# A change to a kernel

A Trainium2 kernel in raw Bass. Each change is traced through the code before it is run; then its result is given, and at the end why.

## The inputs

From the reference program:

~~~python
D_MODEL = 1024
BATCH = 1
SEQ = 256
DEPTH = 1
D_MIX = D_MODEL
D_CONV = D_MIX // 2
CONV_GROUPS = 8
D_GLA = D_MIX - D_CONV
GLA_HEADS = 4
HEAD_V = D_GLA // GLA_HEADS
HEAD_K = HEAD_V // 2
D_GLA_K = GLA_HEADS * HEAD_K
GATE_RANK = 16
GATE_NORMALIZER = 16.0
CHUNK = 64
D_FF = 2816
CONV_WIDTH = 3
EPS = 1e-6
SPLIT_SIZES = (D_CONV, D_CONV, D_CONV,
               D_GLA_K, D_GLA_K, D_GLA, D_GLA,
               GATE_RANK, GATE_RANK)
D_IN = sum(SPLIT_SIZES)
DEPTH_2 = 2
HEAD_DIM = 64
N_HEADS_TOTAL = D_MODEL // HEAD_DIM
N_HEADS_FOX = N_HEADS_TOTAL // 2
N_HEADS_SB = N_HEADS_TOTAL - N_HEADS_FOX
N_HEADS_SWA = N_HEADS_TOTAL
N_KV_SWA = max(1, N_HEADS_SWA // 8)
WINDOW = 128
Q_BLOCK = 128
ROPE_THETA = 500000.0
ROPE_DIM = HEAD_DIM // 4
D_FF_2 = ((8 * D_MODEL // 3 + 127) // 128) * 128
N_EXPERTS = 8
TOP_K = 2
D_FF_EXPERT = 7 * D_MODEL // 2
D_PLE = 256
LN_EPS = 1e-5
N_EVEN = (DEPTH_2 + 1) // 2
N_ODD = DEPTH_2 // 2
DEEPNORM_ALPHA = (2.0 * DEPTH_2) ** 0.25
def setup_inputs(seed=0):
    out = dict(first_inputs(seed))
    for name, value in second_inputs(seed + 1).items():
        if name != "x":
            out[name + "_2"] = value
    return out
def setup_inputs(seed=0):
    import zlib
    import numpy as np
    out = dict(_drawn_inputs(seed))
    spreads = {}
    factors = {'gate_bias_fwd': 3.655, 'gate_bias_bwd': 3.135, 'c_sinks_2': 7.821, 'router_b_2': 6.476}
    for name, (base, spread) in spreads.items():
        noise = np.random.default_rng([zlib.crc32(name.encode()), seed]).standard_normal(out[name].shape)
        drawn = base * np.exp(spread * noise) if base else spread * noise
        out[name] = jnp.asarray(drawn.astype(out[name].dtype))
    for name, factor in factors.items():
        out[name] = (out[name] * factor).astype(out[name].dtype)
    return out
~~~

## The kernel

This version passes the check below. Parts that the changes do not touch are left out, as marked.

~~~python
from contextlib import ExitStack
import concourse.bass as bass
from concourse import mybir
ALU = mybir.AluOpType
ACT = mybir.ActivationFunctionType
F32 = mybir.dt.float32
F32R = mybir.dt.float32r
I32 = mybir.dt.int32
BF16 = mybir.dt.bfloat16
U32 = mybir.dt.uint32
AX_X = mybir.AxisListType.X
P = 128
SEQ, D = 256, 1024
NT = SEQ // P
KD = D // P
NB = 512
RING = 4
CHUNK = 2048
D_HALF = 512
# ... lines 20 to 27 stand in the diff
RMS_EPS, LN_EPS = 1e-6, 1e-5
DH = 64
N_AB = 8
# ... lines 31 to 47 left out
N_STREAM = ["w_in", "w_out", "w_up", "w_down", "ab_in", "ab_out", "ffn_up", "ffn_down", "ple0", "qkv", "c_out",
            "moe", "ple1"]
def weight_plan(w):
# ... lines 51 to 53 left out
    def project(m, k, n):
        return [wide(m, k, n0, min(NB, n - n0)) for n0 in range(0, n, NB)]
# ... lines 56 to 77 left out
def build(nc, a, out, upto="end"):
    weights = dict(
        w_in=a["w_in"][0], w_out=a["w_out"][0], w_up=a["w_up"][0], w_down=a["w_down"][0],
# ... lines 81 to 89 left out
    phase, chunk0 = {}, {}
    c = b = 0
    for name, blocks in plan:
        phase[name], chunk0[name] = [], c
# ... lines 94 to 98 left out
    LOOPS = {"w_up": (5, NB), "ffn_up": (5, NB)}
    with ExitStack() as ctx:
# ... lines 101 to 114 left out
        def layout(first, *specs):
            made = []
            for name, shape, dt in specs:
                made.append(at(name, shape, dt, first))
                first += nbytes(shape)
            return made
        sems = {}
        def S(name):
            if name not in sems:
                sems[name] = ctx.enter_context(nc.semaphore(name))
            return sems[name]
# ... lines 126 to 128 left out
        x = sb("x", [P, NT, D])
        at_y = free[0]
        y = sb("y", [P, NT, D])
        gain = sb("gain", [P, 2, D])
        ident = sb("ident", [P, P])
# ... lines 134 to 147 left out
        route_u = sb("route_u", [P, NT, 8], U32)
        route_i = sb("route_i", [P, 4], I32)
        at_xt = free[0]
# ... lines 151 to 160 stand in the diff
        (kout, st, lrt) = layout(
            o_logd, ("kout", [P, NT, NB], F32),
            ("st", [P, 2, 2, 2 * NT, P], F32),
            ("lrt", [2 * RANK + 1, SEQ], F32))
        (state,) = layout(o_logd + 5 * nbytes([P, 4, SEQ]), ("state", [P, 4, 4, HEAD_V], F32))
        (ht_hi, ht_lo, ug, uv, cw, cw_rows) = layout(
            at_phase, ("ht_hi", [P, KF, SEQ], F32R), ("ht_lo", [P, KF, SEQ], F32R), ("ug", [P, 4, SEQ], F32),
            ("uv", [P, 4, SEQ], F32), ("cw", [P, 3, 2 * KF], F32), ("cw_rows", [2 * KF, 3, P], F32))
        (ks_t, qs_t, ka_t, qa_t, vs, va, s_all, stick, pt, mask_fox, mask_sb, keep_sb, neg_head, lf, fbias, cq, smx) = layout(
# ... lines 170 to 175 left out
        gate_hi, gate_lo = (layout(at_y + t * nbytes([P, D]), (f"gate_{n}", [N_AB, SCW], F32R))[0] for t, n in enumerate(("hi", "lo")))
        (s_first,) = layout(at_xt, ("s_first", [P, N_AB, SCW], F32))
        (p2, qk2, pt2, mask_swa, kdup, rope, rtmp, smx2, sink, s_more) = layout(
# ... lines 179 to 182 left out
        (pn, ppt_hi, ppt_lo) = layout(
            TOP - 3 * nbytes([P, NT, D_PLE]), ("pn", [P, NT, D_PLE], F32), ("ppt_hi", [P, 2, SEQ], F32R),
            ("ppt_lo", [P, 2, SEQ], F32R))
        (busy_first,) = layout(at_phase, ("busy_first", [P, NB], BF16))
        (sig, p_out) = layout(at_phase, ("sig", [P, 2, NT, NB], F32), ("p_out", [P, NT, D], F32))
        (xn_hi, xn_lo, xg_hi, xg_lo, mh_hi, mh_lo, mg, mh, rw, rw_hi, rw_lo) = layout(
            at_phase, ("xn_hi", [P, NT, D], F32R), ("xn_lo", [P, NT, D], F32R), ("xg_hi", [P, KD, P], F32R),
# ... lines 190 to 192 left out
        (ys_hi, ys_lo, sel, selt, gslot) = layout(
            at_xt, ("ys_hi", [P, D], F32R), ("ys_lo", [P, D], F32R), ("sel", [P, NT, P], F32R),
# ... lines 195 to 198 left out
        scr = psum[:, 4:8, :]
# ... lines 200 to 206 left out
        def acc_tall(s, nc_):
            return psum[:, 2 * s:2 * s + -(-nc_ // 2), :].rearrange("p b (f n) -> p (b f) n", n=SEQ)
# ... lines 209 to 216 left out
        def split_loop(eng, name, body, me=None, unroll=False):
            bl = phase[name]
            if name in LOOPS and not unroll:
                trips, _ = LOOPS[name]
# ... lines 221 to 234 left out
        def wait_used(eng, c, r=0):
            eng.wait_ge(S("w_used"), RING + c + RING * r)
        def wait_evacuated(eng, bb, r=0):
            eng.wait_ge(S(f"acc_free{bb % 2}"), bb // 2 + 2 + r)
# ... lines 239 to 245 left out
        def _(sp):
# ... lines 247 to 292 left out
        def kv_place(g, c_):
            order = [[(0, 0), (1, 0), (0, 2), (1, 2), (2, 2), (3, 2)], [(0, 1), (1, 1), (2, 3), (3, 3), (2, 1), (3, 1)]]
            i = order[c_ % 2].index((g, c_))
            return scr[:, 2 * (c_ % 2) + i // 4, (i % 4) * P:(i % 4 + 1) * P]
        gains = [("norm_mix_pre", 0), ("norm_mix_post", 0), ("norm_ffn_pre", 0), ("norm_ffn_post", 0),
# ... lines 298 to 300 left out
        def _(pool):
            def one(ins):
                pool.drain()
            def gain_row(i):
                if i >= 2:
                    pool.wait_ge(S("gain_used"), i - 1)
                g, l = gains[i]
                pool.dma_start(gain[:, i % 2, :], a[g][l:l + 1, :].broadcast_to([P, D]))\
                    .then_inc(S(f"gain_landed{i % 2}"), 16)
# ... lines 310 to 323 stand in the diff
            pool.memset(q_half[:], 0.0).then_inc(S("q_half_zero"), 1)
            for t, v in ((ones, 1.0), (tri_incl, 1.0), (tri_excl, 1.0), (neg_from, -1.0), (neg_ones, -1.0),
                         (tri_fwd, DECAY), (tri_bwd, DECAY)):
# ... lines 327 to 329 left out
            one(None)
            for src, r, cc in (("gate_up_fwd", 0, 0), ("gate_up_bwd", RANK, N_GK)):
                pool.dma_start(gate_w[r:r + RANK, cc:cc + N_GK], a[src][0]).then_inc(S("gate_w_landed"), 16)
            for src, cc in (("gate_bias_fwd", 0), ("gate_bias_bwd", N_GK)):
                pool.dma_start(gate_w[2 * RANK:2 * RANK + 1, cc:cc + N_GK], a[src]).then_inc(S("gate_w_landed"), 16)
            keep(tri_incl[:], [[1, P]], 0, -1)
            keep(tri_excl[:], [[1, P]], -1, -1)
            keep(neg_from[:], [[-1, P]], 0, 1)
            keep(tri_fwd[:], [[1, P]], 0, -1)
            keep(tri_bwd[:], [[-1, P]], 0, 1)
# ... lines 340 to 366 stand in the diff
                pool.dma_start(pn[:], a["p_2"][0, 0].rearrange("(t p) n -> p t n", p=P)).then_inc(S("p_landed"), 16)
            gain_row(2)
            if "w_up" in live:
                gain_row(3)
            if "ab_in" in live:
                for i in (4, 5):
                    gain_row(i)
# ... lines 374 to 378 left out
                one(None)
# ... lines 380 to 388 left out
            if "ffn_up" in live:
                for i in (6, 7):
                    gain_row(i)
            if "qkv" in live:
                pool.wait_ge(S("p_t"), 1)
                pool.dma_start(pn[:], a["p_2"][1, 0].rearrange("(t p) n -> p t n", p=P)).then_inc(S("p_landed"), 16)
                for i in (8, 9):
                    gain_row(i)
                pool.wait_ge(S("ple_x"), 1)
                pool.dma_start(rope[:], a["rope"].rearrange("c (t p) n -> p c t n", p=P)).then_inc(S("rope_landed"), 16)
                pool.dma_start(sink[:], a["c_sinks_2"].broadcast_to([P, N_SWA])).then_inc(S("sink_landed"), 16)
                one(pool.memset(mask_swa[:], 0.0))
# ... lines 401 to 404 left out
            if "moe" in live:
                pool.wait_ge(S("at_y"), 2)
                pool.dma_start(rw[:], a["router_w_2"][0].rearrange("(k p) e -> p k e", p=P)).then_inc(S("rw_landed"), 16)
                for i in (10, 11):
                    gain_row(i)
        @block.scalar
        def _(act):
            me = Place()
            for s in range(2):
                act.sem_inc(S(f"acc_free{s}"), 1)
            def copy(o, i, func=ACT.Copy, **kw):
                return act.activation(o, i, func, **kw)
# ... lines 417 to 420 left out
            def round_to(c, r=0):
                while me.chunk < (c if me.looping else min(c, me.cap)):
                    round_chunk(me.chunk, r, CHUNK if me.looping else width[me.chunk])
                    me.chunk += 1
# ... lines 425 to 434 stand in the diff
            def evacuate(name, dst):
                def body(blocks, r):
                    for bb, cc, n0, n, ps in blocks:
                        round_to(cc + len(ps) + 2, r)
                        wait_used(act, cc + len(ps), r)
                        for t in range(NT):
                            i = copy(dst[:, t, sl(ncol(name, n0, r), n)], acc[bb % 2][t][:, 0:n])
                        i.then_inc(S(f"acc_free{bb % 2}"), 1)
                split_loop(act, name, body, me)
            def log_sigmoid_tail(o, z):
                copy(o, z, ACT.Abs)
                act.drain()
                copy(o, o, ACT.Exp, scale=-1.0)
                act.drain()
                return copy(o, o, ACT.Ln, bias=1.0)
            def squares(name):
                for bb, cc, n0, n, ps in phase[name]:
# ... lines 452 to 460 left out
                    copy(junk[:, t, :], x[:, t, :], ACT.Square, accum_out=stat[:, 6 + t:7 + t])
                    act.drain().then_inc(S("sq_ready"), 1)
# ... lines 463 to 475 stand in the diff
            root(0)
            round_to(1)
            for j in range(2):
                turned(0, j)
            round_to(2)
# ... lines 481 to 495 stand in the diff
            copy(e2[:], cum[:], ACT.Exp, scale=-1.0).then_inc(S("gla_exp"), 1)
# ... lines 497 to 520 stand in the diff
            copy(e2[:], scr[:, :, 0:SEQ], ACT.Square).then_inc(S("o_sq"), 1)
            act.wait_ge(S("o_ms"), 1)
            copy(ss8[:, 1, :], ss8[:, 0, :], ACT.Sqrt).then_inc(S("o_root"), 1)
            act.drain()
            copy(stat[:, 12:13], stat[:, 12:13], ACT.Silu)
            act.wait_ge(S("tile0_done"), 1)
            copy(p0[:, 0, O_GO:O_GO + D_HALF], acc[go_b[0] % 2][0], ACT.Silu).then_inc(S("go_ready"), 1)
# ... lines 528 to 534 stand in the diff
                (bg, cg, n0, n, _), (bv, cv, _, _, _) = blocks
                j, nc_ = n0 // NB, n // P
                end = cv + (cv - cg)
                def middle_tap(h, u, bb):
                    for k in range(nc_):
                        ch = h * KF + 4 * j + k
                        i = copy(u[:, k, :], acc_t(bb % 2, k), scale=cw[:, 1, ch:ch + 1])
# ... lines 542 to 557 left out
            if "w_up" in live:
                squares_x(lambda t: act.wait_ge(S("x_tile"), t + 1))
                root(2)
                operand(2)
# ... lines 562 to 574 left out
            def turned_block(block_, dst, scale=1.0):
                bb, cc, _, _, ps = block_
                wait_used(act, cc + len(ps))
                copy(dst[:], acc_tall(bb % 2, 4), scale=scale).then_inc(S(f"acc_free{bb % 2}"), 1)
            def value_block(block_, dst):
                bb, cc, _, _, ps = block_
# ... lines 581 to 583 left out
                i.then_inc(S(f"acc_free{bb % 2}"), 1)
# ... lines 585 to 639 left out
            def up_gated(blocks, r):
# ... lines 641 to 646 left out
                copy(ug[:, 0:nc_, :], acc_tall(bg % 2, nc_), ACT.Silu).then_inc(S(f"acc_free{bg % 2}"), 1)
# ... lines 648 to 660 left out
            def ple(i, m, r=0):
                blocks = phase[f"ple{i}"]
                round_to(blocks[0][1] + RING, r)
                for bb, cc, n0, n, ps in blocks[0:2]:
# ... lines 665 to 667 left out
                    j.then_inc(S(f"acc_free{bb % 2}"), 1)
                operand(m)
                for q, (bb, cc, n0, n, ps) in enumerate(blocks[2:4]):
# ... lines 671 to 674 left out
                    act.drain().then_inc(S(f"acc_free{bb % 2}"), 1)
# ... lines 676 to 732 left out
            if "moe" in live:
                act.wait_ge(S("rw_landed"), 16)
                copy(rw_hi[:], rw[:]).then_inc(S("rw_hi_ready"), 1)
                operand(9)
# ... lines 737 to 756 left out
        def _(dve):
            me = Place()
            dve.sem_inc(S("lo_ready"), RING)
            TT, STT, TS = dve.tensor_tensor, dve.scalar_tensor_tensor, dve.tensor_scalar
            def split_chunk(k, r, n):
                dve.wait_ge(S("hi_ready"), k + 1 + RING * r)
                TT(w_lo[:, k % RING, 0:n], w_raw[:, k % RING, 0:n], w_hi[:, k % RING, 0:n].bitcast(F32), ALU.subtract)\
                    .then_inc(S("lo_ready"), 1)
            def round_to(c, r=0):
# ... lines 766 to 776 stand in the diff
            def row(i):
                dve.wait_ge(S(f"gain_landed{i % 2}"), 16 * (i // 2 + 1))
                return gain[:, i % 2, :]
            def inverse_root(n):
                dve.drain().then_inc(S("ms_ready"), 1)
                dve.wait_ge(S("root_ready"), n + 1)
                dve.reciprocal(stat[:, 4:6], stat[:, 2:4])
                dve.drain()
            def rms_root(n):
                TS(stat[:, 0:2], stat[:, 6:8], 1.0 / D, RMS_EPS, ALU.mult, ALU.add)
                inverse_root(n)
            def rms_before(n, i):
                dve.wait_ge(S("sq_ready"), 2 * (n + 1))
                rms_root(n)
                g = row(i)
                for t in range(NT):
                    STT(y[:, t, :], x[:, t, :], stat[:, 4 + t:5 + t], g, ALU.mult, ALU.mult)
                    dve.drain().then_inc(S("t_source"), 1)
                dve.sem_inc(S("gain_used"), 1)
            def rms_after(n, i, name, done):
                dve.wait_ge(S("sq_ready"), 2 * (n + 1))
                TT(stat[:, 6:8], stat[:, 8:10], stat[:, 10:12], ALU.add)
                dve.drain()
                rms_root(n)
                g = row(i)
                for t in range(NT):
                    for bb, _, n0, w_, _ in phase[name]:
                        k = STT(y[:, t, n0:n0 + w_], acc[bb % 2][t], stat[:, 4 + t:5 + t], g[:, n0:n0 + w_], ALU.mult, ALU.mult)
                        if t == NT - 1:
                            k.then_inc(S(f"acc_free{bb % 2}"), 1)
                    dve.drain()
                    TT(x[:, t, :], x[:, t, :], y[:, t, :], ALU.add)
                    dve.drain().then_inc(S(done), 1)
                dve.sem_inc(S("gain_used"), 1)
            def add_half(h, part):
                cols = slice(h * NB, (h + 1) * NB)
                for t in range(NT):
                    k = STT(x[:, t, cols], x[:, t, cols], ALPHA, part(t), ALU.mult, ALU.add)
# ... lines 815 to 817 left out
            def follow_add(name):
                for bb, cc, n0, n, ps in phase[name]:
# ... lines 820 to 822 left out
                    dve.sem_inc(S(f"acc_free{bb % 2}"), 1)
            def layer_norm(n, i, src=x):
# ... lines 825 to 828 left out
                TS(stat[:, 0:2], stat[:, 9:12:2], LN_EPS, None, ALU.add)
                inverse_root(n)
                g, b_ = row(i), row(i + 1)
                for t in range(NT):
                    STT(x[:, t, :], src[:, t, :], stat[:, 8 + 2 * t:9 + 2 * t], g, ALU.subtract, ALU.mult)
                    dve.drain()
                    STT(x[:, t, :], x[:, t, :], stat[:, 4 + t:5 + t], b_, ALU.mult, ALU.add)
                    dve.drain().then_inc(S("t_source"), 1)
                dve.sem_inc(S("gain_used"), 2)
            def follow(name):
                def body(blocks, r):
                    for bb, cc, n0, n, ps in blocks:
                        round_to(cc + len(ps) + 2, r)
                split_loop(dve, name, body, me)
            dve.memset(lrt[2 * RANK:2 * RANK + 1, :], 1.0).then_inc(S("lrt_ones"), 1)
            g = row(0)
            for t in range(NT):
                dve.wait_ge(S(f"x_landed{t}"), 16)
                TT(y[:, t, :], x[:, t, :], g, ALU.mult)
            dve.wait_ge(S("sq_ready"), 2)
            rms_root(0)
            for t in range(NT):
                TS(y[:, t, :], y[:, t, :], stat[:, 4 + t:5 + t], None, ALU.mult)
                dve.drain().then_inc(S("t_source"), 1)
            dve.sem_inc(S("gain_used"), 1)
            round_to(1)
            for j in range(2):
                turned(0, j)
# ... lines 857 to 863 stand in the diff
            dve.wait_ge(S("cum_t"), 1)
            cum_ps = scr[:, 0:2, :].rearrange("p b (f n) -> p (b f) n", n=SEQ)
            dve.tensor_copy(cum[:], cum_ps)
            dve.drain().then_inc(S("cum_ready"), 1)
            chunks = lambda t: t.rearrange("p f (c n) -> p f c n", n=GLA_CHUNK)
            for d, last in ((0, GLA_CHUNK - 1), (1, 0)):
                for f in (2 * d, 2 * d + 1):
                    v = chunks(cum[:])[:, f, :, :]
                    i = TT(chunks(e3[:])[:, f, :, :], v[:, :, last:last + 1].broadcast_to([P, 4, GLA_CHUNK]), v, ALU.subtract)
# ... lines 873 to 875 left out
            for d, last in ((0, GLA_CHUNK - 1), (1, 0)):
                dve.tensor_copy(dec[:, 2 * d:2 * d + 2, :], chunks(e1[:])[:, 2 * d:2 * d + 2, :, last])
            dve.drain()
            dve.wait_ge(S("qk0_ready"), 1)
            for n, (e, q) in enumerate(((e1, 0), (e2, 2), (e3, 2))):
                dve.wait_ge(S("gla_exp"), n + 1)
                for d in range(2):
# ... lines 883 to 888 stand in the diff
                dve.wait_ge(S("gla_scores"), d + 1)
                dve.copy_predicated(st[:, d].rearrange("p a b n -> p (a b) n"),
                                    tri[:].bitcast(I32).unsqueeze(1).broadcast_to([P, 8, P]),
# ... lines 892 to 897 stand in the diff
                for g in range(4):
                    src, dst = (step, step + 1) if g < 2 else (3 - step, 2 - step)
                    kv = kv_place(g, src)
                    if step == 0:
                        dve.tensor_copy(state[:, g, dst, :], kv)
                    else:
                        STT(state[:, g, dst, :], state[:, g, src, :], dec[:, g, src:src + 1], kv, ALU.mult, ALU.add)
# ... lines 905 to 910 stand in the diff
            e2h, o8 = (v[:].rearrange("p a (b n) -> p (a b) n", n=HEAD_V) for v in (e2, e3))
            dve.reduce_sum(ss8[:, 2, :], e2h, AX_X)
            dve.drain()
            TS(ss8[:, 0, :], ss8[:, 2, :], 1.0 / HEAD_V, RMS_EPS, ALU.mult, ALU.add).then_inc(S("o_ms"), 1)
            dve.wait_ge(S("o_root"), 1)
            dve.reciprocal(ss8[:, 2, :], ss8[:, 1, :])
            dve.drain()
            heads = lambda v: v.rearrange("p (b a n) -> p a b n", a=2, n=HEAD_V)
            for t in range(NT):
                TT(o8[:, 4 * t:4 * t + 4, :].rearrange("p (a b) n -> p a b n", b=2),
                   scr[:, 2 * t:2 * t + 2, 0:SEQ].rearrange("p a (b n) -> p a b n", n=HEAD_V),
                   ss8[:, 2, 4 * t:4 * t + 4].rearrange("p (a b) -> p a b", b=2).unsqueeze(3).broadcast_to([P, 2, 2, HEAD_V]),
                   ALU.mult)
# ... lines 924 to 936 stand in the diff
                (bg, cg, n0, n, _), (bv, cv, _, _, _) = blocks
                j, nc_ = n0 // NB, n // P
                def outer_taps(h, u, bb):
                    dve.wait_ge(S("tap_mid"), 2 * j + h + 1)
                    for tap in (0, 2):
                        o, s = (slice(1, SEQ), slice(0, SEQ - 1)) if tap == 0 else (slice(0, SEQ - 1), slice(1, SEQ))
                        for k in range(nc_):
                            ch = h * KF + 4 * j + k
                            STT(u[:, k, o], acc_t(bb % 2, k)[:, s], cw[:, tap, ch:ch + 1], u[:, k, o], ALU.mult, ALU.add)
                        dve.drain()
                    dve.sem_inc(S(f"acc_free{bb % 2}"), 1)
                round_to(cv + 2)
                outer_taps(0, ug, bg)
                dve.sem_inc(S("gate_conv"), 1)
# ... lines 951 to 953 left out
                TT(uv[:, 0:nc_, :], ug[:, 0:nc_, :], uv[:, 0:nc_, :], ALU.mult)
                dve.drain().then_inc(S("h_ready"), 1)
                split_h(j, j, nc_)
            def split_h(q, j, nc_):
                dve.wait_ge(S("ht_hi_ready"), q + 1)
                o = (slice(None), slice(4 * j, 4 * j + nc_))
                TT(ht_lo[o], uv[:, 0:nc_, :], ht_hi[o].bitcast(F32), ALU.subtract).then_inc(S("ht_ready"), 1)
            if "w_up" in live:
# ... lines 962 to 964 left out
                operand(2)
                split_loop(dve, "w_up", up_conv, me, unroll=True)
            if "w_down" in live:
                follow("w_down")
                rms_after(3, 3, "w_down", "t_source")
            def masked_scores(q, s_, smx_, mask):
                for h in range(8):
                    dve.wait_ge(S("at_qk"), 8 * q + h + 1)
                    TT(s_[:, h, :], scr[:, h % 4, 0:SCW], mask[:], ALU.add).then_inc(S("at_s"), 1)
# ... lines 974 to 1029 left out
            if "ab_in" in live:
# ... lines 1031 to 1040 left out
                TS(lf[0:N_AB, 0, :], acc[fa_b[0] % 2][0][0:N_AB, 0:SEQ], fbias[0:N_AB, 0:1], None, ALU.add)\
                    .then_inc(S(f"acc_free{fa_b[0] % 2}"), 1)
# ... lines 1043 to 1055 left out
                c_ = lf[0:N_AB, 3, :]
# ... lines 1057 to 1082 left out
                for t in range(NT):
# ... lines 1084 to 1086 left out
                    dve.drain().then_inc(S("t_source"), 1)
# ... lines 1088 to 1092 left out
            def up_gated(blocks, r):
# ... lines 1094 to 1099 left out
                TT(uv[:, 0:nc_, :], ug[:, 0:nc_, :], acc_tall(bv % 2, nc_), ALU.mult).then_inc(S(f"acc_free{bv % 2}"), 1)
# ... lines 1101 to 1125 left out
            if "ple0" in live:
                ple(0, 6)
                dve.sem_inc(S("ple_x"), 1)
            if "qkv" in live:
                dve.sem_inc(S("t_source"), NT)
# ... lines 1131 to 1155 left out
                dve.sem_inc(S("t_source"), NT)
# ... lines 1157 to 1174 left out
            def item(i):
                c0, r = N_BEFORE_MOE, i * R_ITEM
                for j in range(MOE_PAIRS):
# ... lines 1178 to 1184 left out
                    TT(mh[:, j % 2, :], mg[:], psum[:, 2 * (j % 2) + 1, :], ALU.mult).then_inc(S("mh_ready"), 1)
# ... lines 1186 to 1206 left out
            def lo_h(i, j):
                dve.wait_ge(S("mh_hi_ready"), MOE_PAIRS * i + j + 1)
                TT(mh_lo[:, 4 * j:4 * j + 4, :], psum[:, 6 + j % 2, :].rearrange("p (k n) -> p k n", n=P),
                   mh_hi[:, 4 * j:4 * j + 4, :].bitcast(F32), ALU.subtract).then_inc(S("mh_split"), 1)
# ... lines 1211 to 1219 left out
            if "moe" in live:
                dve.wait_ge(S("rw_hi_ready"), 1)
                TT(rw_lo[:], rw[:], rw_hi[:].bitcast(F32), ALU.subtract).then_inc(S("rw_split"), 1)
# ... lines 1223 to 1227 left out
                dve.sem_inc(S("y_added"), 2)
# ... lines 1229 to 1274 left out
                TS(route_i[:, 3:4], eidf[:, 3:4], float(N_EXP), None, ALU.add).then_inc(S("counted"), 1)
# ... lines 1276 to 1312 left out
        def _(pe):
            pe.sem_inc(S("w_used"), RING)
            mm = pe.matmul
            def rows_chunk(bl, i, hi, lo, rc=0, between=None, tiles=(0, 1), mark="w_used"):
                bb, cc, n0, n, ps = bl
                k0, nk, _ = ps[i]
                kmax = ps[-1][0] + ps[-1][1] - 1
                slot = (cc + i) % RING
                pe.wait_ge(S("lo_ready"), RING + cc + i + 1 + RING * rc)
                for kk in range(nk):
                    k = k0 + kk
                    wh = w_hi[:, slot, kk * n:(kk + 1) * n]
                    wl = w_lo[:, slot, kk * n:(kk + 1) * n]
                    for t in tiles:
                        o = acc[bb % 2][t][:, 0:n]
                        mm(o, hi(k, t), wh, start=(k == 0), stop=False)
                        mm(o, hi(k, t), wl, start=False, stop=False)
                        m = mm(o, lo(k, t), wh, start=False, stop=(k == kmax))
                    if between:
                        between(k)
                if mark:
                    m.then_inc(S(mark), 1)
            def wait_acc(bb, r=0):
                pe.wait_ge(S(f"acc_free{bb % 2}"), bb // 2 + 1 + r)
            def products(bl, r, hi, lo, r4=None, used=None):
                ra = 0 if r4 is not None else r
                rc = r if r4 is None else r4
                wait_acc(bl[0], ra)
                for i, (k0, _, _) in enumerate(bl[4]):
                    if used:
                        used(k0)
                    rows_chunk(bl, i, hi, lo, rc)
            def cols_chunk(bl, i, r=0):
                bb, cc, n0, n, ps = bl
                k0, nk, _ = ps[i]
                slot = (cc + i) % RING
                pe.wait_ge(S("lo_ready"), RING + cc + i + 1 + RING * r)
                for kk in range(nk):
                    k = k0 + kk
                    for c_ in range(-(-n // P)):
                        w_ = min(P, n - c_ * P)
                        cols = slice(kk * n + c_ * P, kk * n + c_ * P + w_)
                        o = acc_t(bb % 2, c_)[0:w_, :]
                        mm(o, w_hi[:, slot, cols], xt_hi[:, k, :], start=(k == 0 and c_ % 2 == 0), stop=False,
                           skip_group_check=True)
                        mm(o, w_hi[:, slot, cols], xt_lo[:, k, :], start=False, stop=False, skip_group_check=True)
                        m = mm(o, w_lo[:, slot, cols], xt_hi[:, k, :], start=False, stop=(k == KD - 1),
                               skip_group_check=True)
                m.then_inc(S("w_used"), 1)
            def products_t(bl, r):
                wait_acc(bl[0], r)
                for i in range(len(bl[4])):
                    cols_chunk(bl, i, r)
            xh = lambda k, t: xt_hi[:, k, t * P:(t + 1) * P]
            xl = lambda k, t: xt_lo[:, k, t * P:(t + 1) * P]
            hh = lambda k, t: ht_hi[:, k, t * P:(t + 1) * P]
            hl = lambda k, t: ht_lo[:, k, t * P:(t + 1) * P]
            def turn(o, i):
                return pe.transpose(o, i, ident[:])
            def keep_warm(n, bank=7, of=busy):
                for _ in range(n):
                    mm(psum[:, bank, :], of[:, 0:P], of[:], start=True, stop=True)
            BEFORE = (0, 10, 18, 24, 18, 28, 4, 14, 18, 28, 24)
            def turn_tile(m, src, t):
                pe.wait_ge(S("t_source"), NT * m + t + 1)
                for g in range(2):
                    for k in range(4):
                        i = turn(scr[:, 2 * t + g, k * P:(k + 1) * P], src[:, t, (4 * g + k) * P:(4 * g + k + 1) * P])
                    i.then_inc(S("t_ready"), 1)
            def operand(m, src):
                keep_warm(BEFORE[m], 3 if m == 1 else 7)
                for t in range(NT):
                    if t:
                        keep_warm(4)
                    turn_tile(m, src, t)
                if m not in (6, 10):
                    keep_warm(7, 3)
# ... lines 1390 to 1420 stand in the diff
                for t in range(NT):
                    o = (g % 2) * SEQ + t * P
# ... lines 1423 to 1430 stand in the diff
                for h in range(GLA_HEADS):
                    lane = slice(HEAD_K * (h % 2), HEAD_K * (h % 2 + 1))
                    for t in range(NT):
                        o = ((h // 2) * NT + t) * P
                        i = mm(scr[:, 2 * d + h % 2, o:o + P], e2[lane, 2 * d + h // 2, t * P:(t + 1) * P],
# ... lines 1436 to 1449 stand in the diff
                for c_ in ((0, 1, 2) if g < 2 else (3, 2, 1)):
                    lane = slice(GLA_CHUNK * (c_ % 2), GLA_CHUNK * (c_ % 2 + 1))
                    for hp in range(2):
                        h = 2 * (g % 2) + hp
                        i = mm(kv_place(g, c_)[HEAD_K * hp:HEAD_K * (hp + 1), :],
                               kout[lane, c_ // 2, g * P + hp * HEAD_K:g * P + (hp + 1) * HEAD_K],
                               p0[lane, c_ // 2, O_V + h * HEAD_V:O_V + (h + 1) * HEAD_V], start=True, stop=True)
            i.then_inc(S("gla_kv"), 1)
            wait_acc(go_b[0])
            rows_chunk(go_b, 0, xh, xl)
            pe.wait_ge(S("q_half_ready"), 1)
            pe.wait_ge(S("state_ready"), 1)
            for t in range(NT):
                for h in range(GLA_HEADS):
                    o = scr[:, 2 * t + h % 2, (h // 2) * HEAD_V:(h // 2 + 1) * HEAD_V]
                    v = p0[:, t, O_V + h * HEAD_V:O_V + (h + 1) * HEAD_V]
                    lane = slice(HEAD_K * (h % 2), HEAD_K * (h % 2 + 1))
                    parts = [(st[:, d, h % 2, (h // 2) * NT + t, :], v) for d in range(2)]
                    for c_ in (2 * t, 2 * t + 1):
                        for d in range(2):
                            if c_ != (0 if d == 0 else 3):
                                g = 2 * d + h // 2
                                parts.append((q_half[lane, c_ % 2, g, t * P:(t + 1) * P], state[lane, g, c_, :]))
                    for k, (l, r_) in enumerate(parts):
                        i = mm(o, l, r_, start=(k == 0), stop=(k == len(parts) - 1))
# ... lines 1475 to 1483 stand in the diff
            if "w_up" in live:
                pe.wait_ge(S("cw_landed"), 16)
                wait_phase_evacuated(pe, "w_out")
                for j in range(3):
                    i = pe.transpose(psum[:, 0, j * 2 * KF:(j + 1) * 2 * KF], cw_rows[:, j, :], ident[0:2 * KF, 0:2 * KF])
                i.then_inc(S("cw_turned"), 1)
                operand(2, y)
                pe.wait_ge(S("cw_ready"), 1)
                split_loop(pe, "w_up", up)
            if "w_down" in live:
                project("w_down", hh, hl, lambda k0: pe.wait_ge(S("ht_ready"), k0 // 4 + 1))
# ... lines 1495 to 1638 left out
            if "ffn_down" in live:
                project("ffn_down", hh, hl, lambda k0: pe.wait_ge(S("ht_ready"), KP + k0 // 4 + 1))
# ... lines 1641 to 1650 left out
            if "qkv" in live:
# ... lines 1652 to 1654 left out
                for j in range(3):
                    if j == 2:
                        pe.wait_ge(S("qk2_ready"), 1)
                    for f in range(4 if j < 2 else 2):
                        for t in range(NT):
                            src = p2[:, t, (4 * j + f) * P:(4 * j + f + 1) * P] if j < 2 else \
# ... lines 1661 to 1800 left out
~~~

## The check

Each version is built for the chip and then run in the instruction-level simulator with its race detector on. The run must end, and the outputs must be finite and agree with the reference within bounds. A version can fail by a data race, a semaphore race, a deadlock, NaN or inf, wrong values, a read of memory that it has not written, or a refusal by the build. The simulator fills memory that was never written with NaN and refuses most reads of bytes that still belong to an earlier tile.

## Change 1, to the kernel above

~~~diff
--- before.py
+++ after.py
@@ -20,8 +20,8 @@
 GLA_HEADS, HEAD_K, HEAD_V, GLA_CHUNK, RANK = 4, 64, 128, 64, 16
 N_GK = GLA_HEADS * HEAD_K
 C_GB, C_GC, C_GV, C_Q, C_K, C_V, C_GO, C_LR = 0, 512, 1024, 1536, 1792, 2048, 2560, 3072
-IN_BLOCKS = [(C_GC, D_HALF), (C_LR, 2 * RANK), (C_GV, D_HALF), (C_Q, 2 * N_GK), (C_V, D_HALF), (C_GB, D_HALF), (C_GO, D_HALF)]
-O_GB, O_GC, O_GV, O_V, O_GO, N_P0 = 0, 512, 1024, 1536, 2048, 2560
+IN_BLOCKS = [(C_V, D_HALF), (C_LR, 2 * RANK), (C_Q, 2 * N_GK), (C_GC, D_HALF), (C_GV, D_HALF), (C_GB, D_HALF), (C_GO, D_HALF)]
+O_V, O_GO, N_P0 = 0, 512, 1024
 D_FF = 2816
 KF = D_FF // P
 KP = -(-D_FF // 512)
@@ -151,10 +151,11 @@
         at_phase = at_xt + 2 * nbytes([P, KD, SEQ])
         xt_hi, xt_lo = layout(at_xt, ("xt_hi", [P, KD, SEQ], F32R), ("xt_lo", [P, KD, SEQ], F32R))
         (junk,) = layout(at_xt, ("junk", [P, NT, D], F32))
-        (p0, logd, tmp0, cum, e2, e3, e1, qk0, conv_w, gate_w, dec, ss8, q_half) = layout(
+        (p0, logd, tmp0, cum, e2, e3, e1, qk0, gct, conv_u, ya_hi, ya_lo, cwa, cwa_rows, gate_w, dec, ss8, q_half) = layout(
             at_phase, ("p0", [P, NT, N_P0], F32), ("logd", [P, NT, NB], F32), ("tmp0", [P, NT, NB], F32),
             ("cum", [P, 4, SEQ], F32), ("e2", [P, 4, SEQ], F32), ("e3", [P, 4, SEQ], F32),
-            ("e1", [P, 4, SEQ], F32), ("qk0", [P, 4, SEQ], F32), ("conv_w", [P, 3, D_HALF], F32),
+            ("e1", [P, 4, SEQ], F32), ("qk0", [P, 4, SEQ], F32), ("gct", [P, 4, SEQ], F32), ("conv_u", [P, 4, SEQ], F32),
+            ("ya_hi", [P, 4, SEQ], F32R), ("ya_lo", [P, 4, SEQ], F32R), ("cwa", [P, 3, 4], F32), ("cwa_rows", [4, 3, P], F32),
             ("gate_w", [2 * RANK + 1, 2 * N_GK], F32), ("dec", [P, 4, 4], F32), ("ss8", [P, 3, 8], F32),
             ("q_half", [P, 2, 4, SEQ], F32))
         o_logd = at_phase + nbytes([P, NT, N_P0])
@@ -310,14 +311,14 @@
             def keep(t, pattern, first, per_row, fill=0.0, op=ALU.is_ge):
                 one(pool.affine_select(out=t, in_=t, pattern=pattern, compare_op=op, fill=fill, base=first,
                                        channel_multiplier=per_row))
-            gain_row(0)
-            gain_row(1)
             pool.memset(busy_first[:], 1.0).then_inc(S("busy_ready"), 1)
             pool.memset(ident[:], 0.0)
             one(None)
             pool.affine_select(out=ident[:], in_=ident[:], pattern=[[-1, P]], compare_op=ALU.not_equal, fill=1.0,
                                base=0, channel_multiplier=1).then_inc(S("ident_ready"), 1)
-            pool.dma_start(conv_w[:], a["conv_a"].broadcast_to([P, 3, D_HALF])).then_inc(S("conv_w_landed"), 16)
+            pool.wait_ge(S("t_source"), NT)
+            pool.dma_start(cwa_rows[:], a["conv_a"][0].rearrange("j (k p) -> k j p", p=P)).then_inc(S("cwa_landed"), 16)
+            gain_row(1)
             pool.dma_start(head_gain[:], a["gla_head_norm"].broadcast_to([P, HEAD_V])).then_inc(S("head_gain_landed"), 16)
             pool.dma_start(rb_row[:], a["router_b_2"].broadcast_to([P, N_EXP])).then_inc(S("rb_landed"), 16)
             pool.memset(gate_w[:], 0.0)
@@ -340,27 +341,16 @@
             keep(tri_fwd[:, GLA_CHUNK:P], [[0, P - GLA_CHUNK]], -GLA_CHUNK, 1)
             keep(tri_bwd[:, 0:GLA_CHUNK], [[0, GLA_CHUNK]], GLA_CHUNK - 1, -1)
             pool.drain().then_inc(S("tri_ready"), 1)
-            gc_b, _, gv_b, _, _, gb_b, _ = phase["w_in"]
-            wait_evacuated(pool, gc_b[0])
-            wait_evacuated(pool, gv_b[0])
-            pool.wait_ge(S("conv_w_landed"), 16)
-            gc, gv = p0[:, :, O_GC:O_GC + D_HALF], p0[:, :, O_GV:O_GV + D_HALF]
-            ya = y[:, :, 0:D_HALF]
-            one(pool.tensor_tensor(gc, gc, gv, ALU.mult))
-            pool.memset(gv, 0.0)
-            one(pool.memset(ya, 0.0))
-            for dst, src in ((gv[1:P, :, :], gc[0:P - 1, :, :]), (gv[0:1, 1:2, :], gc[P - 1:P, 0:1, :]),
-                             (ya[0:P - 1, :, :], gc[1:P, :, :]), (ya[P - 1:P, 0:1, :], gc[0:1, 1:2, :])):
-                pool.dma_start(dst, src).then_inc(S("shift_landed"), 16)
-            pool.wait_ge(S("shift_landed"), 64)
-            for dst, tap in ((ya, 2), (gv, 0), (gc, 1)):
-                for t in range(NT):
-                    pool.tensor_tensor(dst[:, t, :], dst[:, t, :], conv_w[:, tap, :], ALU.mult)
+            pool.wait_ge(S("mid_tap"), 1)
+            quarters = lambda v: v.rearrange("p (t a) n -> p t a n", a=2)
+            taps, kept = quarters(conv_u[:]), quarters(gct[:])
+            left = y[:, :, 0:D_HALF].rearrange("p t (a n) -> p t a n", a=2)
+            weight = lambda tap: quarters(cwa[:, tap, :].unsqueeze(2).broadcast_to([P, 4, SEQ]))
+            pool.tensor_tensor(left, taps, weight(0), ALU.mult)
             one(None)
-            one(pool.tensor_tensor(gv, gv, gc, ALU.add))
-            one(pool.tensor_tensor(ya, ya, gv, ALU.add))
-            wait_evacuated(pool, gb_b[0])
-            pool.tensor_tensor(ya, ya, p0[:, :, O_GB:O_GB + D_HALF], ALU.mult).then_inc(S("ya_ready"), 1)
+            pool.tensor_tensor(taps, taps, weight(2), ALU.mult)
+            one(pool.tensor_tensor(kept[:, :, :, 1:SEQ], kept[:, :, :, 1:SEQ], left[:, :, :, 0:SEQ - 1], ALU.add))
+            pool.tensor_tensor(kept[:, :, :, 0:SEQ - 1], kept[:, :, :, 0:SEQ - 1], taps[:, :, :, 1:SEQ], ALU.add)                .then_inc(S("conv_ready"), 1)
             if "w_up" in live:
                 pool.wait_ge(S("t_source"), 2 * NT)
                 pool.dma_start(cw_rows[:], a["conv_ffn"][0].rearrange("j (k p) -> k j p", p=P)).then_inc(S("cw_landed"), 16)
@@ -425,10 +415,10 @@
             def root(n):
                 act.wait_ge(S("ms_ready"), n + 1)
                 copy(stat[:, 2:4], stat[:, 0:2], ACT.Sqrt).then_inc(S("root_ready"), 1)
-            def turned(m, j):
+            def turned(m, j, n=1):
                 act.wait_ge(S("t_ready"), 4 * m + j + 1)
                 copy(xt_hi[:, 4 * (j % 2):4 * (j % 2) + 4, (j // 2) * P:(j // 2 + 1) * P],
-                     scr[:, j, :].rearrange("p (k n) -> p k n", n=P)).then_inc(S("xt_hi_ready"), 1)
+                     scr[:, j, :].rearrange("p (k n) -> p k n", n=P)).then_inc(S("xt_hi_ready"), n)
             def operand(m):
                 for j in range(4):
                     turned(m, j)
@@ -463,13 +453,14 @@
             def pace(name):
                 for bb, cc, n0, n, ps in phase[name]:
                     round_to(cc + len(ps) + 2)
-            gc_b, lr_b, gv_b, qk_b, v_b, gb_b, go_b = phase["w_in"]
+            v_b, lr_b, qk_b, gc_b, gv_b, gb_b, go_b = phase["w_in"]
             def tokens_block(block_, o):
                 bb, cc, _, n, ps = block_
                 wait_used(act, cc + len(ps))
                 for t in range(NT):
                     i = copy(p0[:, t, o:o + n], acc[bb % 2][t][:, 0:n])
                 i.then_inc(S(f"acc_free{bb % 2}"), 1)
+            act.dma_start(gain[:, 0, :], a["norm_mix_pre"][0:1, :].broadcast_to([P, D])).then_inc(S("gain_landed0"), 16)
             act.wait_ge(S("busy_ready"), 1)
             copy(stat[:, 12:13], busy_first[:, 0:1], ACT.Sqrt)
             squares_x(lambda t: act.wait_ge(S(f"x_landed{t}"), 16))
@@ -481,15 +472,18 @@
             for j in range(2, 4):
                 turned(0, j)
             round_to(4)
-            tokens_block(gc_b, O_GC)
+            tokens_block(v_b, O_V)
             wait_used(act, lr_b[1] + 1)
             copy(lrt[0:2 * RANK, :], acc_t(lr_b[0] % 2, 0)[0:2 * RANK, :]).then_inc(S("lrt_ready"), 1)
             act.drain().then_inc(S(f"acc_free{lr_b[0] % 2}"), 1)
             round_to(6)
             act.wait_ge(S("gate_pre"), 1)
             log_sigmoid_tail(tmp0[:], scr[:, 2:4, :]).then_inc(S("gate_ln"), 1)
-            round_to(7)
-            tokens_block(gv_b, O_GV)
+            wait_used(act, qk_b[1] + len(qk_b[4]))
+            heads_t = acc_tall(qk_b[0] % 2, 4)
+            copy(qk0[:, 0:2, :], heads_t[:, 0:2, :], scale=HEAD_K ** -0.5)
+            copy(qk0[:, 2:4, :], heads_t[:, 2:4, :]).then_inc(S("qk0_ready"), 1)
+            act.drain().then_inc(S(f"acc_free{qk_b[0] % 2}"), 1)
             round_to(8)
             act.wait_ge(S("cum_ready"), 1)
             copy(e1[:], cum[:], ACT.Exp).then_inc(S("gla_exp"), 1)
@@ -497,24 +491,26 @@
             round_to(9)
             act.wait_ge(S("cum_rest"), 1)
             copy(e3[:], e3[:], ACT.Exp).then_inc(S("gla_exp"), 1)
-            wait_used(act, qk_b[1] + len(qk_b[4]))
-            heads_t = acc_tall(qk_b[0] % 2, 4)
-            copy(qk0[:, 0:2, :], heads_t[:, 0:2, :], scale=HEAD_K ** -0.5)
-            copy(qk0[:, 2:4, :], heads_t[:, 2:4, :]).then_inc(S("qk0_ready"), 1)
-            act.drain().then_inc(S(f"acc_free{qk_b[0] % 2}"), 1)
+            wait_used(act, gc_b[1] + len(gc_b[4]))
+            copy(gct[:], acc_tall(gc_b[0] % 2, 4)).then_inc(S("gc_ready"), 1)
+            act.drain().then_inc(S(f"acc_free{gc_b[0] % 2}"), 1)
             round_to(11)
-            tokens_block(v_b, O_V)
             act.wait_ge(S("q_in"), 1)
             act.wait_ge(S("q_half_zero"), 1)
             for par in range(2):
                 v = lambda t: t.rearrange("p g (c q n) -> p (g c) q n", q=2, n=GLA_CHUNK)[:, :, par, :]
                 i = copy(v(q_half[:, par]), v(e1[:]))
             i.then_inc(S("q_half_ready"), 1)
+            act.wait_ge(S("conv_in"), 1)
+            for k in range(4):
+                i = copy(gct[:, k, :], conv_u[:, k, :], scale=cwa[:, 1, k:k + 1])
+            i.then_inc(S("mid_tap"), 1)
             round_to(13)
             for t in range(NT):
                 act.wait_ge(S("kout_t"), t + 1)
                 copy(kout[:, t, :], scr[:, 3 * t, :]).then_inc(S("kout_ready"), 1)
-            tokens_block(gb_b, O_GB)
+            act.wait_ge(S("ya_ready"), 1)
+            copy(ya_hi[:], gct[:]).then_inc(S("ya_hi_ready"), 1)
             round_to(15)
             act.wait_ge(S("gla_o"), NT)
             act.wait_ge(S("e2_free"), 1)
@@ -528,7 +524,8 @@
             wait_used(act, go_b[1] + len(go_b[4]))
             copy(p0[:, 1, O_GO:O_GO + D_HALF], acc[go_b[0] % 2][1], ACT.Silu).then_inc(S("go_ready"), 1)
             act.drain().then_inc(S(f"acc_free{go_b[0] % 2}"), 1)
-            operand(1)
+            turned(1, 1, 2)
+            turned(1, 3, 2)
             squares("w_out")
             root(1)
             def up_conv(blocks, r):
@@ -766,11 +763,11 @@
                 while me.chunk < (c if me.looping else min(c, me.cap)):
                     split_chunk(me.chunk, r, CHUNK if me.looping else width[me.chunk])
                     me.chunk += 1
-            def turned(m, j):
+            def turned(m, j, n=1):
                 dve.wait_ge(S("xt_hi_ready"), 4 * m + j + 1)
                 o = (slice(None), slice(4 * (j % 2), 4 * (j % 2) + 4), slice((j // 2) * P, (j // 2 + 1) * P))
                 TT(xt_lo[o], scr[:, j, :].rearrange("p (k n) -> p k n", n=P), xt_hi[o].bitcast(F32), ALU.subtract)\
-                    .then_inc(S("xt_ready"), 1)
+                    .then_inc(S("xt_ready"), n)
             def operand(m):
                 for j in range(4):
                     turned(m, j)
@@ -857,7 +854,11 @@
             round_to(2)
             for j in range(2, 4):
                 turned(0, j)
-            round_to(7)
+            dve.wait_ge(S("cwa_turned"), 1)
+            dve.tensor_copy(cwa[:], scr[:, 0, 0:12].rearrange("p (j k) -> p j k", k=4))
+            dve.drain().then_inc(S("cwa_ready"), 1)
+            round_to(6)
+            v_b, lr_b, qk_b, gc_b, gv_b, gb_b, go_b = phase["w_in"]
             dve.wait_ge(S("gate_ln"), 1)
             STT(logd[:], scr[:, 2:4, :], 0.0, tmp0[:], ALU.min, ALU.subtract).then_inc(S("logd_ready"), 1)
             round_to(8)
@@ -883,6 +884,11 @@
                     i = TT(e[:, 2 * d:2 * d + 2, :], e[:, 2 * d:2 * d + 2, :], qk0[:, q:q + 2, :], ALU.mult)
                 i.then_inc(S(("q_in", "k_in", "k_out")[n]), 1)
             round_to(11)
+            wait_used(dve, gv_b[1] + len(gv_b[4]))
+            dve.wait_ge(S("gc_ready"), 1)
+            TT(conv_u[:], gct[:], acc_tall(gv_b[0] % 2, 4), ALU.mult)
+            dve.drain().then_inc(S("conv_in"), 1)
+            dve.sem_inc(S(f"acc_free{gv_b[0] % 2}"), 1)
             dve.memset(st[:], 0.0)
             dve.drain()
             for d, tri in ((0, tri_fwd), (1, tri_bwd)):
@@ -892,6 +898,11 @@
                                     scr[:, 2 * d:2 * d + 2, :].rearrange("p b (k n) -> p (b k) n", n=P))\
                     .then_inc(S("st_ready"), 1)
             round_to(13)
+            wait_used(dve, gb_b[1] + len(gb_b[4]))
+            dve.wait_ge(S("conv_ready"), 1)
+            TT(gct[:], gct[:], acc_tall(gb_b[0] % 2, 4), ALU.mult)
+            dve.drain().then_inc(S("ya_ready"), 1)
+            dve.sem_inc(S(f"acc_free{gb_b[0] % 2}"), 1)
             dve.wait_ge(S("gla_kv"), 1)
             dve.wait_ge(S("q_half_ready"), 1)
             for step in range(3):
@@ -905,6 +916,8 @@
                 dve.drain()
             dve.sem_inc(S("state_ready"), 1)
             dve.sem_inc(S("e2_free"), 1)
+            dve.wait_ge(S("ya_hi_ready"), 1)
+            TT(ya_lo[:], gct[:], ya_hi[:].bitcast(F32), ALU.subtract).then_inc(S("ya_split"), 1)
             round_to(15)
             dve.wait_ge(S("head_gain_landed"), 16)
             dve.wait_ge(S("o_sq"), 1)
@@ -924,13 +937,13 @@
             dve.drain()
             TT(o8, o8, head_gain[:].unsqueeze(1).broadcast_to([P, NT * GLA_HEADS, HEAD_V]), ALU.mult)
             dve.drain()
-            dve.wait_ge(S("ya_ready"), 1)
             for t in range(NT):
                 dve.wait_ge(S("go_ready"), t + 1)
                 TT(heads(y[:, t, D_HALF:D]), o8[:, 4 * t:4 * t + 4, :].rearrange("p (a b) n -> p a b n", b=2),
                    heads(p0[:, t, O_GO:O_GO + D_HALF]), ALU.mult)
                 dve.drain().then_inc(S("t_source"), 1)
-            operand(1)
+            turned(1, 1, 2)
+            turned(1, 3, 2)
             follow("w_out")
             rms_after(1, 1, "w_out", "x_tile")
             def up_conv(blocks, r):
@@ -1390,31 +1403,36 @@
                 pe.wait_ge(S("xt_ready"), 4 * (m + 1))
             def project(name, hi, lo, used=None):
                 split_loop(pe, name, lambda blocks, r: [products(b_, r, hi, lo, used=used) for b_ in blocks])
-            gc_b, lr_b, gv_b, qk_b, v_b, gb_b, go_b = phase["w_in"]
+            v_b, lr_b, qk_b, gc_b, gv_b, gb_b, go_b = phase["w_in"]
             pe.wait_ge(S("busy_ready"), 1)
             keep_warm(12, 7, busy_first)
             pe.wait_ge(S("ident_ready"), 1)
             turn_tile(0, y, 0)
-            wait_acc(gc_b[0])
+            wait_acc(v_b[0])
             pe.wait_ge(S("xt_ready"), 2)
-            rows_chunk(gc_b, 0, xh, xl, tiles=(0,), mark=None)
+            rows_chunk(v_b, 0, xh, xl, tiles=(0,), mark=None)
             turn_tile(0, y, 1)
-            rows_chunk(gc_b, 1, xh, xl, tiles=(0,), mark=None)
+            rows_chunk(v_b, 1, xh, xl, tiles=(0,), mark=None)
             pe.wait_ge(S("xt_ready"), 4)
             for i in range(2):
-                rows_chunk(gc_b, i, xh, xl, tiles=(1,))
+                rows_chunk(v_b, i, xh, xl, tiles=(1,))
             products_t(lr_b, 0)
-            wait_acc(gv_b[0])
-            rows_chunk(gv_b, 0, xh, xl)
+            pe.wait_ge(S("cwa_landed"), 16)
+            for j in range(3):
+                i = pe.transpose(scr[:, 0, 4 * j:4 * j + 4], cwa_rows[:, j, :], ident[0:4, 0:4])
+            i.then_inc(S("cwa_turned"), 1)
+            wait_acc(qk_b[0])
+            cols_chunk(qk_b, 0)
             pe.wait_ge(S("lrt_ready"), 1)
             pe.wait_ge(S("lrt_ones"), 1)
             pe.wait_ge(S("gate_w_landed"), 64)
             for t in range(NT):
                 i = mm(scr[:, 2 + t, :], lrt[:, t * P:(t + 1) * P], gate_w[:], start=True, stop=True)
             i.then_inc(S("gate_pre"), 1)
-            rows_chunk(gv_b, 1, xh, xl)
-            wait_acc(qk_b[0])
-            cols_chunk(qk_b, 0)
+            cols_chunk(qk_b, 1)
+            wait_acc(gc_b[0])
+            cols_chunk(gc_b, 0)
+            pe.wait_ge(S("cwa_ready"), 1)
             pe.wait_ge(S("logd_ready"), 1)
             pe.wait_ge(S("tri_ready"), 1)
             for g in range(4):
@@ -1423,8 +1441,8 @@
                     i = mm(scr[:, g // 2, o:o + P], logd[:, t, g * P:(g + 1) * P], (tri_fwd if g < 2 else tri_bwd)[:],
                            start=True, stop=True)
             i.then_inc(S("cum_t"), 1)
-            cols_chunk(qk_b, 1)
-            products(v_b, 0, xh, xl)
+            cols_chunk(gc_b, 1)
+            products_t(gv_b, 0)
             pe.wait_ge(S("q_in"), 1)
             pe.wait_ge(S("k_in"), 1)
             for d in range(2):
@@ -1436,14 +1454,14 @@
                                e1[lane, 2 * d + h // 2, t * P:(t + 1) * P], start=True, stop=True)
                 i.then_inc(S("gla_scores"), 1)
             wait_acc(gb_b[0])
-            rows_chunk(gb_b, 0, xh, xl)
+            cols_chunk(gb_b, 0)
             pe.wait_ge(S("k_out"), 1)
             pe.wait_ge(S("st_ready"), 2)
             for t in range(NT):
                 for g in range(4):
                     i = turn(scr[:, 3 * t, g * P:(g + 1) * P], e3[:, g, t * P:(t + 1) * P])
                 i.then_inc(S("kout_t"), 1)
-            rows_chunk(gb_b, 1, xh, xl)
+            cols_chunk(gb_b, 1)
             pe.wait_ge(S("kout_ready"), 2)
             wait_evacuated(pe, v_b[0])
             for g in range(4):
@@ -1475,9 +1493,22 @@
                 i.then_inc(S("gla_o"), 1)
             rows_chunk(go_b, 1, xh, xl, tiles=(0,), mark="tile0_done")
             rows_chunk(go_b, 1, xh, xl, tiles=(1,))
-            wait_evacuated(pe, gb_b[0])
-            operand(1, y)
-            project("w_out", xh, xl)
+            yh, yl = ((lambda k, t, first=f, rest=r: (first if k < 4 else rest)[:, k, t * P:(t + 1) * P])
+                      for f, r in ((ya_hi, xt_hi), (ya_lo, xt_lo)))
+            def turn_heads(k):
+                if k == 1:
+                    for t in range(NT):
+                        pe.wait_ge(S("t_source"), NT + t + 1)
+                        for c_ in range(4):
+                            i = turn(scr[:, 2 * t + 1, c_ * P:(c_ + 1) * P], y[:, t, (4 + c_) * P:(5 + c_) * P])
+                        i.then_inc(S("t_ready"), 2)
+            out_b = phase["w_out"]
+            pe.wait_ge(S("ya_split"), 1)
+            wait_acc(out_b[0][0])
+            rows_chunk(out_b[0], 0, yh, yl, between=turn_heads)
+            pe.wait_ge(S("xt_ready"), 8)
+            rows_chunk(out_b[0], 1, yh, yl)
+            products(out_b[1], 0, yh, yl)
             def up(blocks, r):
                 for b_ in blocks:
                     products_t(b_, r)
~~~

### Trace

1. The diff in order.
 - `IN_BLOCKS` is reordered to v, lr, qk, gc, gv, gb, go; `p0` shrinks to 1024 columns.
 - The layout adds `gct`, `conv_u`, `ya_hi`, `ya_lo`, `cwa`, `cwa_rows` and drops `conv_w`.
 - Pool: row 0 of `gain` moves to an ACT DMA. The `cwa_rows` DMA and `gain_row(1)` wait on `t_source` >= 2. The convolution becomes four multiplies and adds on `conv_u`, `gct` and `y`.
 - ACT: `turned` gains `n`; blocks are reordered; `gc_ready`, `mid_tap`, `ya_hi_ready` are added; `operand(1)` becomes two `turned` calls.
 - DVE: a wait on `cwa_turned`, the `cwa` copy out of `scr[:, 0]`, `round_to(6)` in place of `round_to(7)`, then `conv_in`, `ya_ready`, `ya_split`.
 - PE: reordered products, the `cwa_rows` transposes, and `w_out` reading `ya_*` for k < 4.

2. Space and overlays. `p0` falls from 20 KiB to 8 KiB; four 4 KiB buffers plus 1600 bytes replace the 6 KiB `conv_w`. The offset of `gate_w` goes from 54 KiB to 52 KiB + 1600, so the phase shrinks. `busy_first` shares bytes with `p0[:, 0, 0:256]`, which is now the early-written v area. Its readers are the PE `keep_warm(12, 7, busy_first)`, in front of v's matmuls on PE, and an ACT copy, with the drains of `squares_x` between it and the write. `tokens_block(v_b, O_V)` waits on `w_used`, and the Trainium skill states that matmuls complete in program order. That closes.

3. Late overlays. `cw_rows` occupies 52 KiB + 544 to + 2080, over `cwa_rows` and the head of `gate_w`. Its DMA waits for `t_source` >= 4, which DVE reaches only after `go_ready`, far behind the PE reads of both. `ug` and `uv` cover `ya_hi` and `ya_lo`; they are written only after w_up products, which follow w_out on PE. No conflict.

4. Gain rows. The ACT DMA raises `gain_landed0` to 16, and DVE's `row(0)` waits for 16. `gain_row(2)` waits `gain_used` >= 1, given after row 0 was read. One increment is in flight at a time.

5. Accumulators. Blocks are v0, lr1, qk2, gc3, gv4, gb5, go6, then w_out 7 and 8. `acc_free0` receives 1 + v + qk + gv + go = 5, and block 8 asks 8//2+1 = 5. `acc_free1` receives 1 + lr + gc + gb = 4, and block 7 asks 4. The totals agree.

6. Convolution on Pool. `kept[1:]` gains `left[0:255]`, and `kept[0:255]` gains `taps[1:]`, with weights 0 and 2. Drains sit before each dependent read. ACT's centre tap finishes first through `mid_tap`. Operands are all SBUF, legal for Pool. The arithmetic is right.

7. Chunk numbers, needed for the PE and DVE hand-off. `rows_chunk(v_b, 0, ...)` and `rows_chunk(v_b, 1, ...)` show two pieces for v: 2048/512 = 4 k-rows each. So v is chunks 0 and 1. The lr block is 32 columns by 8 k-rows, 256 in all: one chunk, number 2. The qk block is chunks 3 and 4.

8. What must PE have before `cwa_turned`? In order: `rows_chunk(v_b, i, ..., tiles=(1,))`, `products_t(lr_b, 0)`, `pe.wait_ge(S("cwa_landed"), 16)`, three transposes, `i.then_inc(S("cwa_turned"), 1)`. `products_t` calls `cols_chunk(lr_b, 0)`, which does `pe.wait_ge(S("lo_ready"), RING + cc + i + 1 + RING * r)`. With cc = 2, i = 0, r = 0 this asks for 4 + 2 + 0 + 1 = 7.

9. What has DVE given to `lo_ready` by then? `dve.sem_inc(S("lo_ready"), RING)` gives 4. `round_to(1)` runs the loop `while me.chunk < ...` once, for chunk 0: 5. After `turned(0, 0)` and `turned(0, 1)`, `round_to(2)` splits chunk 1: 6. Then `turned(0, 2)`, `turned(0, 3)`, which raise only `xt_ready`. The next line is now `dve.wait_ge(S("cwa_turned"), 1)`. The split of chunk 2 lies in `round_to(6)`, two instructions below that wait. In the old text `round_to(7)` stood at this place with no wait before it.

10. Could `lo_ready` reach 7 by another hand? In the printed lines only `split_chunk` and the starting `sem_inc` raise it, and both are on DVE. ACT's `round_to(4)` raises the hi side for chunks 2 and 3, which `split_chunk` consumes through `hi_ready`; it does not replace the split. The sanity check on the constants: chunk 0 asks for 5, available after `round_to(1)`; chunk 1 asks for 6, available after `round_to(2)`. The scheme is exact with no slack, so 6 never satisfies 7.

11. Could DVE pass its wait instead? `cwa_turned` has one increment, on the last transpose on PE, and that stands behind lr's matmuls in PE's stream. The Trainium skill states that each engine runs its own instruction stream and synchronises only through semaphores, and that MATMULs start in program order; its only reordering pulls LDWEIGHTS ahead. The transposes cannot overtake a matmul held at `lo_ready` >= 7. PE waits for DVE's chunk 2 and DVE waits for PE's transposes: a closed cycle.

12. The rest freezes behind it. ACT gets through `tokens_block(v_b, O_V)`, since v needs only chunks 0 and 1, and stops at `wait_used(act, lr_b[1] + 1)`, which needs chunk 2 used. Pool stops at `mid_tap`. Nothing that reaches the cycle uses data or timing, so it happens on every schedule.

13. Anything before that point? Up to chunk 1 the new accesses are the `gain` DMA, `busy_first` against `p0` (step 2), and `cwa_rows`, whose DMA writes bytes not used earlier in the printed lines. None fails first. The cycle in steps 8 to 11 is certain, while no other fault was found, so the forecast is that the run stops with PE and DVE waiting on each other.

Verdict before the run: it deadlocks (chance of passing: 3 in 100).

### Result

The version deadlocked.

~~~text
DeadlockException: Deadlock detected!
simulate(): machine quiescent with 43 timeline(s) still parked — deadlock:
  core 0 I-1676: parked on SemWait { wait: SyncWait { sync_type: semaphore, id: 120, ant_name: Some("mid_tap"), wait_mode: sem_ge_imm, wait_value: Some(1), wait_reg: None }, receive_overhead_ns: 35 }
  core 0 I-172: parked on SemWait { wait: SyncWait { sync_type: semaphore, id: 102, ant_name: Some("lo_ready"), wait_mode: sem_ge_imm, wait_value: Some(7), wait_reg: None }, receive_overhead_ns: 0 }
  core 0 I-1800: parked on SemWait { wait: SyncWait { sync_type: semaphore, id: 140, ant_name: Some("w_used"), wait_mode: sem_ge_imm, wait_value: Some(7), wait_reg: None }, receive_overhead_ns: 8 }
  core 0 I-3010: parked on SemWait { wait: SyncWait { sync_type: semaphore, id: 206, ant_name: Some("cwa_turned"), wait_mode: sem_ge_imm, wait_value: Some(1), wait_reg: None }, receive_overhead_ns: 7 }
  core 0 I-4616: parked on SemWait { wait: SyncWait { sync_type: semaphore, id: 102, ant_name: Some("lo_ready"), wait_mode: sem_ge_imm, wait_value: Some(7), wait_reg: None }, receive_overhead_ns: 29 }
[cut]
~~~

## Trying a fix

Steps 8 to 11 found it: I-172 and I-4616 show `lo_ready` >= 7, chunk 2's split, and I-3010 shows DVE on `cwa_turned` >= 1. A repair must split chunk 2 before that wait; `round_to(3)` does exactly this.

~~~diff
--- before.py
+++ after.py
@@ -855,4 +855,5 @@
             for j in range(2, 4):
                 turned(0, j)
+            round_to(3)
             dve.wait_ge(S("cwa_turned"), 1)
             dve.tensor_copy(cwa[:], scr[:, 0, 0:12].rearrange("p (j k) -> p j k", k=4))
~~~

ACT rounds chunk 2 in its `round_to(4)` without needing `cwa_turned`, so DVE can raise `lo_ready` to 7 and PE reaches the transposes. Chunk 3 is first needed after them. `round_to(6)` then continues at chunk 3, so no count changes. Later chunk, `acc_free` and `xt_ready` counts agree in the printed lines; the risk is a race or a wait in left-out lines that the deadlock hid. Chance of passing: 86 in 100.

The patched version stopped with an error in the simulator.

~~~text
RuntimeError: Attempt to update semaphore #125 gain_landed0 in software dma but it must start at 0 and instead its value is 16
~~~

### A second try, on top of the first

The run shows the deadlock gone and a fault that it hid. The message names `gain_landed0` (semaphore 125): a software DMA must find it at 0 and finds 16. The new `act.dma_start(gain[:, 0, :], ...)` is a hardware-queue DMA and adds those 16. `gain_row(2)` on Pool then issues the first software DMA on the same semaphore, since 2 % 2 is 0. Before the change all rows came from Pool, so the first one met 0. Trace step 4 counted increments but not the kind of queue. A repair must keep one kind of DMA on the semaphore. Returning only row 0 to `gain_row(0)` does so, keeps `row(i)`'s counts and adds no semaphore; a separate one for ACT would also do. The other printed Pool DMA semaphores have no printed ACT DMA.

~~~diff
--- before.py
+++ after.py
@@ -312,4 +312,5 @@
                 one(pool.affine_select(out=t, in_=t, pattern=pattern, compare_op=op, fill=fill, base=first,
                                        channel_multiplier=per_row))
+            gain_row(0)
             pool.memset(busy_first[:], 1.0).then_inc(S("busy_ready"), 1)
             pool.memset(ident[:], 0.0)
@@ -461,5 +462,4 @@
                     i = copy(p0[:, t, o:o + n], acc[bb % 2][t][:, 0:n])
                 i.then_inc(S(f"acc_free{bb % 2}"), 1)
-            act.dma_start(gain[:, 0, :], a["norm_mix_pre"][0:1, :].broadcast_to([P, D])).then_inc(S("gain_landed0"), 16)
             act.wait_ge(S("busy_ready"), 1)
             copy(stat[:, 12:13], busy_first[:, 0:1], ACT.Sqrt)
~~~

Row 0 raises `gain_landed0` from 0 to 16 by a Pool DMA, as in the passing kernel, and `gain_row(2)` still waits for `gain_used` >= 1, so each later row follows the read of the earlier one. `gain_row(0)` waits for nothing and stands in front of Pool's wait on `t_source`, so no cycle arises. Space and other counts stay. What remains is a race or wrong value later in the run, not yet seen. Chance of passing: 90 in 100.

The patched version passed the check.

The run confirms both repairs together: the added `round_to(3)` opens the cycle, and `gain_row(0)` on Pool cures the refusal. On a chip the patched version was not run. It gives up the change's ACT load of gain row 0. "A repair must keep one kind of DMA on the semaphore" goes too far: the message asks only that the semaphore start at 0 for the software DMA, and no run tried a hardware DMA after it. "A repair must split chunk 2 before that wait" goes too far as well: by the printed lines, moving PE's wait on `cwa_landed` and its three transposes ahead of `products_t(lr_b, 0)` would also open the cycle (not run).

## Why change 1 failed

Two rules decide the case. The first comes from the code's semaphore arithmetic and the order of each stream: what an engine needs before it signals must not stand behind a wait for that signal. Before the change `round_to(7)` stood there with no `cwa_turned` wait in front. Engines synchronise only through semaphores (step 11), so a chip would likely hang as well (not run).

The second rule was hidden by the deadlock: a software DMA needs its semaphore at 0 at its first use. It comes from the second message, and the Trainium skill's DMA page likewise asks for a dedicated semaphore that is 0 at first DMA use.

The trace in hindsight. The forecast of the deadlock was right. Steps 8 and 9 decided it, and they hold. Step 7's chunk numbers are borne out by the result: `w_used` >= 7 is `RING` + 2 + 1, so lr is chunk 2. Step 12's forecast of ACT at `w_used` and Pool at `mid_tap` agrees with I-1800 and I-1676. Two instructions are parked at `lo_ready` >= 7; one is likely PE's lr product, but the message names the engine of neither. Step 10 limited itself to printed raisers of `lo_ready`; the result agrees.

Step 4 missed a second fault: it counted the increments of `gain_landed0` without asking which kind of queue raised it first. The deadlock came earlier and hid this. The patched version ran to the end, so the closures in steps 2, 3, 5 and 6 met no objection from the check.

To carry over. When a new cross-engine wait is put ahead of a paced producer loop, count what that loop has already signalled and compare it with what the other engine needs before the increment being waited for. When a DMA moves to another engine's queue, check also which kinds of DMA now share its semaphore, and that it is still 0 at the first software DMA.
